# A change to a kernel

A Trainium2 kernel in Tile. Each change is traced through the code before it is run; then its result is given, and at the end why.

## The inputs

From the reference program:

~~~python
D_MODEL = 1024
BATCH = 1
SEQ = 512
DEPTH = 1
N_GROUPS_A = 8
GROUP_DIM_A = 64
WIDTH_A = N_GROUPS_A * GROUP_DIM_A
CHUNK = 128
N_HEADS_B = 8
HEAD_DIM_B = 64
WIDTH_B = N_HEADS_B * HEAD_DIM_B
MOBA_BLOCK = 256
MOBA_TOPK = 3
Q_BLOCK = 64
ROPE_THETA = 10000.0
D_FF = 2816
CONV_WIDTH = 3
DEEPNORM_ALPHA = (2.0 * DEPTH) ** 0.25
DEEPNORM_BETA = (8.0 * DEPTH) ** -0.25
LN_EPS = 1e-5
PROJ_WIDTH = 2 * WIDTH_A + 3 * WIDTH_B + 2 * D_MODEL
kernel_name = "hybrid_sgu_moba_convffn_deepnorm"
_first_inputs = setup_inputs
_narrow_inputs = setup_inputs
~~~

The reference program's inputs, by name, type and shape:

~~~text
x: float32 [1, 512, 1024]
w_in: float32 [1, 1024, 4608]
b_gate: float32 [1, 2048]
sgu_ln_g: float32 [1, 512]
sgu_ln_b: float32 [1, 512]
w_spatial: float32 [1, 8, 128, 128]
b_spatial: float32 [1, 8, 128]
w_branch_a: float32 [1, 512, 1024]
w_branch_b: float32 [1, 512, 1024]
w_out: float32 [1, 1024, 1024]
ln1_g: float32 [1, 1024]
ln1_b: float32 [1, 1024]
w_up: float32 [1, 1024, 5632]
conv_w: float32 [1, 3, 5632]
conv_b: float32 [1, 5632]
w_down: float32 [1, 2816, 1024]
ln2_g: float32 [1, 1024]
ln2_b: float32 [1, 1024]
~~~

## The kernel

This version passes the check below.

~~~python
from collections import deque
from contextlib import ExitStack
from functools import partial
import numpy as np
import concourse.bass as bass
import concourse.tile as tile
from concourse import mybir
from concourse._compat import with_exitstack
from concourse.masks import make_identity
F32 = mybir.dt.float32
F32R = mybir.dt.float32r
AF = mybir.ActivationFunctionType
ALU = mybir.AluOpType
AX = mybir.AxisListType
P = 128
S = 512
TT = S // P
D = 1024
KT = D // P
W = 512
NG = 8
NH = 8
HD = 64
HP = NH // 2
FF = 2816
NP = FF // P
ALPHA = float(2.0 ** 0.25)
EPS = 1e-5
THETA = 10000.0
CH = 1024
RAW_BUFS = 4
SPLIT_BUFS = 3
WAKE = 8
N_TOK = 5
C_GATE = 4 * N_TOK
C_BRANCH = C_GATE + 16
C_OUT = C_BRANCH + 8
C_UP = C_OUT + 8
C_DOWN = C_UP + 2 * NP
NQ = NP // 2
GROUPS = [(p, min(2, NQ - p)) for p in range(0, NQ, 2)]
TAIL = 3
NZ = 8
FIRST = [(w, g) for g in range(len(GROUPS))
         for w in (("B11", "Tq", "T3", "T2") if g < len(GROUPS) - 1 else ("T2", "B11", "T3", "Tq"))]
EARLY = {12: ("B21", 0), 16: ("B21", 1)}
LAST = [("B22", g) for g in range(TAIL, len(GROUPS))]
DOWN = []
for _n, _key in enumerate(FIRST):
    DOWN += [EARLY[_n], _key] if _n in EARLY else [_key]
DOWN += [("B21", g) for g in range(2, len(GROUPS))] + [("B22", g) for g in range(len(GROUPS))]
AT = {key: C_DOWN + i for i, key in enumerate(DOWN)}
N_CHUNKS = C_DOWN + len(DOWN)
PLAIN = {"B11": 0, "B12": 1, "B22": 2, "B21": 3}
SUMS = {"Tq": 0, "T3": 1, "T2": 2}
@with_exitstack
def decoder_layer(ctx: ExitStack, tc: tile.TileContext, wts, wd, xT, x, rope, wsp, par, sgu_gb, ln_gb, out):
    nc = tc.nc
    ctx.enter_context(tc.manual_schedule())
    const = ctx.enter_context(tc.tile_pool(name="const", bufs=1))
    big = ctx.enter_context(tc.tile_pool(name="big", bufs=18))
    ring = ctx.enter_context(tc.tile_pool(name="ring", bufs=SPLIT_BUFS))
    raws = ctx.enter_context(tc.tile_pool(name="raws", bufs=RAW_BUFS))
    t4 = ctx.enter_context(tc.tile_pool(name="t4", bufs=4))
    small = ctx.enter_context(tc.tile_pool(name="small", bufs=4))
    dram = ctx.enter_context(tc.tile_pool(name="dram", bufs=1, space=bass.MemoryType.DRAM))
    psum = ctx.enter_context(tc.tile_pool(name="psum", bufs=1, space=bass.MemoryType.PSUM))
    def unit(shape, dt, name):
        return big.tile(shape, dt, tag="u", name=name)
    def bank(i, name):
        return psum.tile([P, 512], F32, tag=f"bank{i}", name=name)
    def f32(ap):
        return ap.bitcast(F32)
    def split(hi, lo, src, sub=nc.vector):
        nc.scalar.activation(hi, src, AF.Copy)
        sub.tensor_sub(lo, src, f32(hi))
    fill = deque()
    def tick(n=1):
        for _ in range(min(n, len(fill))):
            fill.popleft()()
    def flush():
        tick(len(fill))
    prm = const.tile([P, 208], F32, name="prm")
    bg = prm[:, 0:16]
    bs = prm[:, 16:24]
    cw = prm[:, 24:24 + 132].rearrange("p (k f) -> p k f", k=3)
    cb = prm[:, 156:200]
    tabs = unit([P, 2, 4, 4, 64], F32, "tabs")
    sgb = tabs[:, 1].rearrange("p a b c -> p (a b c)")
    wt = unit([P, 2, NG, P], F32, "wt")
    raw, whl = {}, {}
    state = {"dma": 0, "split": 0}
    resident = set(range(C_OUT + 4, C_OUT + 8)) | {C_UP + 3} | {AT[key] for key in list(EARLY.values()) + LAST}
    with_chunk = {
        5: lambda: nc.sync.dma_start(tabs[:, 0], rope),
        8: lambda: nc.sync.dma_start(sgb, sgu_gb.partition_broadcast(P)),
        9: lambda: nc.sync.dma_start(wt[:, 0], wsp),
        10: lambda: nc.sync.dma_start(prm, par),
    }
    sums = dram.tile([3, P, NQ * 512], F32, name="sums")
    sum4 = dram.tile([2, P, NQ * 512], F32, name="sum4")
    fvs = dram.tile([NQ - NZ, P, 2, 3, 256], F32, name="fvs")
    x1s = dram.tile([2, P, 2 * D], F32, name="x1s")
    def source(i):
        if i < C_DOWN:
            return wts[i]
        w, g = DOWN[i - C_DOWN]
        p, n = GROUPS[g]
        at = wd[PLAIN[w]] if w in PLAIN else sums[SUMS[w]]
        return at[:, p * 512:(p + n) * 512]
    def issue(n):
        while state["dma"] < min(n, N_CHUNKS):
            i = state["dma"]
            raw[i] = raws.tile([P, CH], F32, tag="raw", name=f"raw{i}")
            if i == 0:
                for kk in range(2):
                    c = slice(kk * 512, (kk + 1) * 512)
                    nc.sync.dma_start(raw[i][:, c], wts[i][:, c])
            else:
                s = source(i)
                nc.sync.dma_start(raw[i][:, :s.shape[1]], s)
            if i in with_chunk:
                with_chunk[i]()
            state["dma"] += 1
    def split_to(n, sub=nc.vector):
        while state["split"] < min(n, N_CHUNKS):
            i = state["split"]
            issue(i + 1)
            if i in resident:
                t = unit([P, 2, CH], F32R, f"res{i}")
                h, l = t[:, 0], t[:, 1]
            else:
                h = ring.tile([P, CH], F32R, tag="wh", name=f"wh{i}")
                l = ring.tile([P, CH], F32R, tag="wl", name=f"wl{i}")
            n_c = source(i).shape[1]
            split(h[:, :n_c], l[:, :n_c], raw.pop(i)[:, :n_c], sub)
            whl[i] = (h, l)
            state["split"] += 1
            issue(i + 1 + RAW_BUFS)
    def chunk(i, ahead=3):
        split_to(i + ahead)
        return whl.pop(i)
    def mm3(ps, wh, wl, ah, al, w_moving, start, stop):
        if w_moving:
            nc.tensor.matmul(ps, ah, wh, start=start, stop=False)
            nc.tensor.matmul(ps, ah, wl, start=False, stop=False)
            nc.tensor.matmul(ps, al, wh, start=False, stop=stop)
        else:
            nc.tensor.matmul(ps, wh, ah, start=start, stop=False)
            nc.tensor.matmul(ps, wh, al, start=False, stop=False)
            nc.tensor.matmul(ps, wl, ah, start=False, stop=stop)
    def hl_tiles(name, n):
        ts = [unit([P, 2, 2, 512], F32R, f"{name}{i}") for i in range(n)]
        hi = lambda k: ts[k // 2][:, k % 2, 0]
        lo = lambda k: ts[k // 2][:, k % 2, 1]
        return ts, hi, lo
    ident = const.tile([P, P], F32, name="ident")
    make_identity(nc, ident)
    wake = bank(7, "wake")
    for i in range(WAKE):
        nc.tensor.matmul(wake[:, 0:P], ident, ident, start=True, stop=True)
    xs, xh, xl = hl_tiles("xT", KT // 2)
    xraw = [t4.tile([P, 2, 512], F32, tag="t4", name=f"xr{i}") for i in range(KT // 2)]
    nc.scalar.dma_start(xraw[0][:, 0], xT[:, 0])
    issue(1)
    nc.scalar.dma_start(xraw[0][:, 1], xT[:, 1])
    for i in range(1, KT // 2):
        nc.sync.dma_start(xraw[i], xT[:, 2 * i:2 * i + 2])
        issue(min(i + 1, RAW_BUFS))
    issue(RAW_BUFS)
    mask = const.tile([P, P], F32, name="mask")
    nc.gpsimd.memset(mask, 0.0)
    nc.gpsimd.affine_select(mask, mask, pattern=[[-1, P]], compare_op=ALU.is_ge, fill=-3.0e38,
                            base=0, channel_multiplier=1)
    mhalf = const.tile([P, TT], F32, name="mhalf")
    nc.gpsimd.memset(mhalf, -0.5)
    def first_splits():
        h = ring.tile([P, CH], F32R, tag="wh", name="wh0")
        l = ring.tile([P, CH], F32R, tag="wl", name="wl0")
        r = raw.pop(0)
        for kk in range(2):
            c = slice(kk * 512, (kk + 1) * 512)
            nc.scalar.activation(xh(kk), xraw[0][:, kk], AF.Copy)
            nc.vector.tensor_copy(h[:, c], r[:, c])
            nc.vector.tensor_sub(l[:, c], r[:, c], f32(h[:, c]))
            nc.vector.tensor_sub(xl(kk), xraw[0][:, kk], f32(xh(kk)))
        whl[0] = (h, l)
        state["split"] = 1
        issue(1 + RAW_BUFS)
    def proj_block(b, banks, hooks, done=None):
        for j in range(4):
            if b == 0:
                if j == 0:
                    first_splits()
                if j + 1 < 4:
                    split(xs[j + 1][:, :, 0], xs[j + 1][:, :, 1], xraw[j + 1])
            h, l = chunk(4 * b + j, 2 if b == 0 and j < 2 else 3)
            if j in hooks:
                hooks[j]()
            tok = lambda t: slice(t * P, (t + 1) * P)
            wc = lambda kk: slice(kk * 512, (kk + 1) * 512)
            if b == 0 and j == 0:
                for a, w in ((xh, h), (xh, l), (xl, h)):
                    for t in range(TT):
                        nc.tensor.matmul(banks[t], a(0)[:, tok(t)], w[:, wc(0)], start=(a is xh and w is h), stop=False)
            for i in range(2 * TT):
                kk, t = (i // TT, i % TT) if j < 3 else (i % 2, i // 2)
                k = 2 * j + kk
                if b == 0 and k == 0:
                    continue
                mm3(banks[t], h[:, wc(kk)], l[:, wc(kk)], xh(k)[:, tok(t)], xl(k)[:, tok(t)], True,
                    k == 0, k == KT - 1)
                tick()
                if k == KT - 1 and done:
                    done(t)
        flush()
    def whole(banks):
        return [((ps, 0, 512),) for ps in banks]
    def banks_of(name, ids):
        return [bank(i, f"{name}{t}") for t, i in enumerate(ids)]
    def rope_tile(ps, t, which, r, m):
        cosT, sinT = tabs[:, 0, 2 * which, t], tabs[:, 0, 2 * which + 1, t]
        pv, rv, mv = (z.rearrange("p (h d) -> p h d", h=NH) for z in (ps, r[:, t], m[:, t]))
        nc.vector.tensor_mul(mv[:, :, 0:32], pv[:, :, 32:64], sinT[:, None, 0:32].to_broadcast([P, NH, 32]))
        nc.vector.tensor_mul(mv[:, :, 32:64], pv[:, :, 0:32], sinT[:, None, 32:64].to_broadcast([P, NH, 32]))
        nc.vector.tensor_mul(rv, pv, cosT[:, None, :].to_broadcast([P, NH, HD]))
        nc.gpsimd.tensor_add(r[:, t], r[:, t], m[:, t])
    halves = ((slice(0, 64), slice(64, 128)), (slice(64, 128), slice(0, 64)))
    qs, kd, kl = [], [], []
    def put_q(z, tok):
        for (own, other), d in zip(halves, qs):
            nc.scalar.activation(d[own, :, tok], z[own], AF.Copy)
            nc.vector.tensor_sub(d[other, :, tok], z[own], f32(d[own, :, tok]))
    def put_k(z, tok):
        for (own, other), d, e in zip(halves, kd, kl):
            nc.scalar.activation(d[own, :, tok], z[own], AF.Copy)
            nc.vector.tensor_sub(e[own, :, tok], z[own], f32(d[own, :, tok]))
            nc.scalar.activation(d[other, :, tok], f32(d[own, :, tok]), AF.Copy)
            nc.vector.tensor_copy(e[other, :, tok], f32(e[own, :, tok]))
    def head_transpose(r, t, b, name, put):
        rv = r[:, t].rearrange("p (a k) -> p a k", a=HP)
        got = {}
        def one(hp):
            if hp == 0:
                got["ps"] = bank(b, name).rearrange("p (a k) -> p a k", a=HP)
            nc.tensor.transpose(got["ps"][:, hp], rv[:, hp], ident)
            if hp == HP - 1:
                nc.scalar.activation(rv, got["ps"], AF.Copy)
                put(rv, slice(t * P, (t + 1) * P))
        return [partial(one, hp) for hp in range(HP)]
    def rope_hooks(src, which, name, put, ids):
        r = unit([P, TT, 512], F32, f"{name}r")
        def ropes():
            m = unit([P, TT, 512], F32, f"{name}m")
            for t in range(TT):
                rope_tile(src[t], t, which, r, m)
        def transposes(ts):
            for t in ts:
                fill.extend(head_transpose(r, t, ids[t], f"{name}t{t}", put))
        return {0: ropes, 1: lambda: transposes((0, 1)), 2: lambda: transposes((2, 3))}
    units = [(hp, t) for hp in range(HP) for t in range(TT)]
    live, Y = {}, {}
    def qk(n, b0):
        hp, t = units[n]
        N = (t + 1) * P
        sc = [bank(b0 + s, f"s{n}_{s}") for s in range(2)]
        nm = small.tile([P, 2], F32, tag="nm", name=f"nm{n}")
        sm = small.tile([P, 2], F32, tag="sm", name=f"sm{n}")
        pr = t4.tile([P, 2, 512], F32, tag="t4", name=f"p{n}")
        def one():
            for s in range(2):
                q = qs[s][:, hp, t * P:(t + 1) * P]
                nc.tensor.matmul(sc[s][:, :N], q, kd[s][:, hp, :N], start=True, stop=False)
                nc.tensor.matmul(sc[s][:, :N], q, kl[s][:, hp, :N], start=False, stop=True)
            for s in range(2):
                nc.vector.tensor_add(sc[s][:, N - P:N], sc[s][:, N - P:N], mask)
                nc.vector.tensor_reduce(nm[:, s:s + 1], sc[s][:, :N], axis=AX.X, op=ALU.max, negate=True)
                nc.scalar.activation(pr[:, s, :N], sc[s][:, :N], AF.Exp, bias=nm[:, s:s + 1], accum_out=sm[:, s:s + 1])
            rc = small.tile([P, 2], F32, tag="rc", name=f"rc{n}")
            nc.vector.reciprocal(rc, sm)
            for s in range(2):
                nc.vector.tensor_scalar(pr[:, s, :N], pr[:, s, :N], rc[:, s:s + 1], None, op0=ALU.mult)
            live[n] = pr
        return [one]
    def pt(n, b0):
        hp, t = units[n]
        N = (t + 1) * P
        def one():
            ps, pr = [bank(b0 + s, f"tp{n}_{s}") for s in range(2)], live[n]
            tr = t4.tile([P, 2, 512], F32, tag="t4", name=f"pt{n}")
            for s in range(2):
                for k in range(t + 1):
                    c = slice(k * P, (k + 1) * P)
                    nc.tensor.transpose(ps[s][:, c], pr[:, s, c], ident)
                nc.scalar.activation(tr[:, s, :N], ps[s][:, :N], AF.Copy)
            live[n] = tr
        return [one]
    def av(n):
        hp, t = units[n]
        def one():
            if t == 0:
                Y[hp] = bank(2 + hp % 2, f"Y{hp}")
            tr = live.pop(n)
            for k in range(t + 1):
                for s in range(2):
                    nc.tensor.matmul(Y[hp][s * 64:s * 64 + 64, t * P:(t + 1) * P],
                                     v[:, k, (2 * hp + s) * 64:(2 * hp + s) * 64 + 64], tr[:, s, k * P:(k + 1) * P],
                                     start=(k == 0), stop=(k == t))
            if t == TT - 1:
                split(ybh(hp), ybl(hp), Y.pop(hp))
        return [one]
    kb = banks_of("k", (0, 1, 2, 3))
    proj_block(0, kb, {})
    kl.extend(unit([P, HP, S], F32R, f"kl{s}") for s in range(2))
    kd.extend(unit([P, HP, S], F32R, f"kd{s}") for s in range(2))
    qb = banks_of("q", (4, 5, 6, 7))
    proj_block(1, qb, rope_hooks(kb, 1, "k", put_k, (0, 1, 2, 3)))
    nc.gpsimd.affine_select(wt[:, 1], wt[:, 0], pattern=[[0, NG], [1, P]], compare_op=ALU.is_ge, fill=0.0,
                            base=0, channel_multiplier=-1)
    qs.extend(unit([P, HP, S], F32R, f"qs{s}") for s in range(2))
    va = banks_of("va", (0, 1, 2, 3))
    proj_block(2, va, rope_hooks(qb, 0, "q", put_q, (4, 5, 6, 7)))
    vg = unit([P, TT, W], F32, "vg")
    def v_norm():
        mv = small.tile([P, TT, 2], F32, tag="mv", name="mvA")
        rs = small.tile([P, TT], F32, tag="rs", name="rsA")
        for t in range(TT):
            nc.scalar.activation(vg[:, t], va[t], AF.Gelu)
            st = small.tile([P, 6], F32, tag="st", name=f"stA{t}")
            nc.vector.bn_stats(st, vg[:, t])
            nc.vector.bn_aggr(mv[:, t], st)
        nc.vector.tensor_scalar(rs, mv[:, :, 1], EPS, None, op0=ALU.add)
        nc.gpsimd.tensor_tensor(rs, rs, mhalf, op=ALU.pow)
        for t in range(TT):
            nc.vector.scalar_tensor_tensor(vg[:, t], vg[:, t], mv[:, t, 0:1], sgb[:, 0:W],
                                           op0=ALU.subtract, op1=ALU.mult)
            nc.vector.scalar_tensor_tensor(vg[:, t], vg[:, t], rs[:, t:t + 1], sgb[:, W:2 * W],
                                           op0=ALU.mult, op1=ALU.add)
    ua = banks_of("ua", (4, 5, 6, 7))
    proj_block(3, ua, {0: v_norm, 2: lambda: fill.extend(qk(0, 0)),
                       3: lambda: fill.extend([lambda: None] * 2 + pt(0, 2) + qk(1, 0))})
    u = unit([P, TT, W], F32, "u")
    ya, yah, yal = hl_tiles("yA", 2)
    def u_gelu():
        for t in range(TT):
            nc.scalar.activation(u[:, t], ua[t], AF.Gelu)
    def mix(i):
        ps = bank(4 + i, f"sg{i}")
        for a in range(2):
            g = 2 * i + a
            o = ps[:, a * 256:(a + 1) * 256].rearrange("p (c d) -> p c d", c=TT)
            nc.tensor.matmul(o, wt[:, 1, g], vg[:, :, g * 64:(g + 1) * 64], start=True, stop=True)
        for a in range(2):
            g = 2 * i + a
            o = ps[:, a * 256:(a + 1) * 256].rearrange("p (c d) -> p c d", c=TT)
            uu = u[:, :, g * 64:(g + 1) * 64]
            nc.vector.scalar_tensor_tensor(uu, o, bs[:, g:g + 1], uu, op0=ALU.add, op1=ALU.mult)
    yt = {}
    def ya_transpose(k, half):
        if half == 0:
            yt[k] = bank((4, 5, 6, 7)[k], f"yt{k}")
        for t in (2 * half, 2 * half + 1):
            nc.tensor.transpose(yt[k][:, t * P:(t + 1) * P], u[:, t, k * P:(k + 1) * P], ident)
        if half == 1:
            split(yah(k), yal(k), yt.pop(k))
    vb = banks_of("vb", (2, 3, 0, 1))
    v = unit([P, TT, W], F32, "v")
    def v_copy(t):
        if t < 2:
            nc.vector.tensor_copy(v[:, t], vb[t])
        else:
            nc.scalar.activation(v[:, t], vb[t], AF.Copy)
    proj_block(4, vb, {0: u_gelu, 1: lambda: fill.extend(partial(mix, i) for i in range(4)),
                       2: lambda: fill.extend(partial(ya_transpose, i // 2, i % 2) for i in range(8))}, v_copy)
    gt, yb = [], {}
    def yb_at(k, i):
        if k // 2 not in yb:
            yb[k // 2] = unit([P, 2, 2, 512], F32R, f"yB{k // 2}")
        return yb[k // 2][:, k % 2, i]
    ybh, ybl = (lambda k: yb_at(k, 0)), (lambda k: yb_at(k, 1))
    for n in range(16):
        h, l = chunk(C_GATE + n)
        ps = bank(n % 2, f"g{n}")
        slots = [[] for _ in range(KT)]
        if n < 13:
            slots[0] += qk(n + 2, 4)
        if n == 12:
            slots[6] += qk(15, 4)
        if n + 1 < 16:
            slots[3] += pt(n + 1, 6)
        slots[3] += av(n)
        for k in range(KT):
            mm3(ps, h[:, k * P:(k + 1) * P], l[:, k * P:(k + 1) * P], xh(k), xl(k), False, k == 0, k == KT - 1)
            for f in slots[k]:
                f()
        if n % 4 == 0:
            gt.append(unit([P, 4, 512], F32, f"gt{n // 4}"))
        nc.scalar.activation(gt[n // 4][:, n % 4], ps, AF.Identity, bias=bg[:, n:n + 1])
    xres = unit([P, 2, D], F32, "x01"), unit([P, 2, D], F32, "x23")
    def xt(t):
        return xres[t // 2][:, t % 2]
    lnp = unit([P, 2, D], F32, "lnp")
    mt, mh, ml = hl_tiles("m", KT // 2)
    for f in range(KT):
        h, l = chunk(C_BRANCH + f)
        ga, gb = gt[f // 4][:, f % 4], gt[2 + f // 4][:, f % 4]
        nc.scalar.activation(ga, ga, AF.Sigmoid)
        nc.scalar.activation(gb, gb, AF.Sigmoid)
        pa, pb = bank(4 + 2 * (f % 2), f"ba{f}"), bank(5 + 2 * (f % 2), f"bb{f}")
        for k in range(4):
            mm3(pa, h[:, k * P:(k + 1) * P], l[:, k * P:(k + 1) * P], yah(k), yal(k), False, k == 0, k == 3)
        for k in range(4):
            c = slice((4 + k) * P, (5 + k) * P)
            mm3(pb, h[:, c], l[:, c], ybh(k), ybl(k), False, k == 0, k == 3)
        nc.vector.tensor_mul(ga, pa, ga)
        nc.vector.tensor_mul(gb, pb, gb)
        nc.vector.tensor_add(ga, ga, gb)
        split(mh(f), ml(f), ga)
        if f == 2:
            for i in range(2):
                nc.gpsimd.dma_start(xres[i], x[:, 2 * i:2 * i + 2])
            nc.gpsimd.dma_start(lnp.rearrange("p a d -> p (a d)"), ln_gb[0].partition_broadcast(P))
    def tok_half(first, n_k, banks, ah, al, stop=True):
        for j in range(n_k // 2):
            h, l = chunk(first + j)
            for i in range(2 * TT):
                kk, t = (i // TT, i % TT) if 2 * j + 2 < n_k else (i % 2, i // 2)
                k = 2 * j + kk
                tok = slice(t * P, (t + 1) * P)
                for ps, lo, hi in banks[t]:
                    c = slice(kk * 512 + lo, kk * 512 + hi)
                    mm3(ps, h[:, c], l[:, c], ah(k)[:, tok], al(k)[:, tok], True, k == 0, stop and k == n_k - 1)
                tick()
    def residual(t, ps, lo, hi):
        nc.vector.scalar_tensor_tensor(xt(t)[:, lo:hi], xt(t)[:, lo:hi], ALPHA, ps, op0=ALU.mult, op1=ALU.add)
    def stats(t, st, i, lo, hi):
        nc.vector.bn_stats(st[:, i], xt(t)[:, lo:hi])
    def norm(t, st, i, quick):
        mv = small.tile([P, 2], F32, tag="mvl", name=f"mv{i}{t}")
        rs = small.tile([P, 1], F32, tag="rsl", name=f"rs{i}{t}")
        nc.vector.bn_aggr(mv, st.rearrange("p a b -> p (a b)"))
        nc.vector.tensor_scalar(rs, mv[:, 1:2], EPS, None, op0=ALU.add)
        nc.gpsimd.tensor_tensor(rs, rs, mhalf[:, 0:1], op=ALU.pow)
        halves = slice(0, 512), slice(512, 1024)
        for c in halves:
            nc.vector.scalar_tensor_tensor(xt(t)[:, c], xt(t)[:, c], mv[:, 0:1], lnp[:, 0, c],
                                           op0=ALU.subtract, op1=ALU.mult)
        for c in halves:
            if quick:
                nc.vector.scalar_tensor_tensor(xt(t)[:, c], xt(t)[:, c], rs, lnp[:, 1, c], op0=ALU.mult, op1=ALU.add)
            else:
                nc.scalar.activation(xt(t)[:, c], xt(t)[:, c], AF.Copy, scale=rs)
                nc.gpsimd.tensor_add(xt(t)[:, c], xt(t)[:, c], lnp[:, 1, c])
    b0 = banks_of("o0", (0, 1, 2, 3))
    tok_half(C_OUT, KT, whole(b0), mh, ml)
    split_to(C_OUT + 8)
    split_to(C_UP + 3, nc.gpsimd)
    sts = [small.tile([P, 2, 6], F32, tag="sts", name=f"st1{t}") for t in range(TT)]
    for t in range(TT):
        residual(t, b0[t], 0, 512)
        stats(t, sts[t], 0, 0, 512)
    res = [whl.pop(C_OUT + 4 + j) for j in range(4)]
    x1, x1h, x1l = hl_tiles("x1T", KT // 2)
    def x1_transpose(t):
        tok = slice(t * P, (t + 1) * P)
        got = {}
        def one(k):
            if k % 4 == 0:
                got["ps"] = bank(2 * (t % 2) + k // 4, f"xt{t}_{k // 4}").rearrange("p (b k) -> p b k", b=4)
            nc.tensor.transpose(got["ps"][:, k % 4], xt(t)[:, k * P:(k + 1) * P], ident)
            if k % 4 == 3:
                for i in (k // 2 - 1, k // 2):
                    b = 2 * (i % 2)
                    split(x1[i][:, :, 0, tok], x1[i][:, :, 1, tok], got["ps"][:, b:b + 2])
        fill.extend(partial(one, k) for k in range(KT))
    for t in range(TT):
        tok = slice(t * P, (t + 1) * P)
        ps = bank(4 + t, f"o1{t}")
        if t >= 2:
            x1_transpose(t - 2)
        for k in range(KT):
            h, l = res[k // 2]
            c = slice((k % 2) * 512, (k % 2) * 512 + 512)
            mm3(ps, h[:, c], l[:, c], mh(k)[:, tok], ml(k)[:, tok], True, k == 0, k == KT - 1)
            tick(2)
        flush()
        residual(t, ps, 512, 1024)
        stats(t, sts[t], 1, 512, 1024)
        norm(t, sts[t], 0, t >= 2)
    fu, fz, held = {}, [], {}
    def conv_ffn_tail(n, ps):
        p, odd = n // 2, n % 2
        ac = t4.tile([P, 2, 512], F32, tag="t4", name=f"cv{n}")
        fs = [s * NP + p + odd * NQ for s in range(2)]
        for s, f in enumerate(fs):
            nc.scalar.activation(ac[:, s], ps[s], AF.Identity, bias=cb[:, f:f + 1], scale=cw[:, 2, f:f + 1])
        for s, f in enumerate(fs):
            for tap, sh in ((1, 1), (0, 2)):
                nc.vector.scalar_tensor_tensor(ac[:, s, sh:], ps[s][:, :S - sh], cw[:, tap, f:f + 1], ac[:, s, sh:],
                                               op0=ALU.mult, op1=ALU.add)
        nc.scalar.activation(ac[:, 0], ac[:, 0], AF.Gelu)
        if not odd:
            held[p] = t4.tile([P, 4, 256], F32, tag="t4", name=f"sa{p}")
            nc.vector.tensor_mul(held[p][:, 2:4].rearrange("p a b -> p (a b)"), ac[:, 0], ac[:, 1])
            return
        if p < NZ:
            if p % 4 == 0:
                fz.append(unit([P, 4, 2, 256], F32, f"fz{p // 4}"))
            z = fz[p // 4][:, p % 4]
        else:
            z = ac[:, 1].rearrange("p (a b) -> p a b", a=2)
        sa = held.pop(p)
        def combine():
            nc.vector.tensor_mul(z.rearrange("p a b -> p (a b)"), ac[:, 0], ac[:, 1])
            nc.vector.tensor_sub(sa[:, 0], z[:, 0], sa[:, 2])
            nc.vector.tensor_add(sa[:, 1], sa[:, 3], sa[:, 0])
            nc.vector.tensor_sub(sa[:, 2], sa[:, 3], sa[:, 2])
            fu[p] = unit([P, 2, 4, 256], F32R, f"fu{p}")
            split(fu[p][:, 0], fu[p][:, 1], sa)
            if p >= NZ:
                return second
            return lambda: None
        def second():
            if p >= NZ:
                s4 = ac[:, 0, 0:256]
                nc.vector.tensor_sub(s4, sa[:, 1], z[:, 1])
                v2 = unit([P, 2, 3, 256], F32R, f"fvp{p}")
                split(v2[:, 0, 0:2], v2[:, 1, 0:2], z)
                split(v2[:, 0, 2], v2[:, 1, 2], s4)
                nc.sync.dma_start(fvs[p - NZ], f32(v2))
        if p == NQ - 1:
            return combine
        combine()()
    def up_banks(n):
        b = (4, 6, 0, 2)[n % 4]
        return [bank(b + s, f"up{n}_{s}") for s in range(2)]
    def up_part(ps, h, l, lo, hi):
        for k in range(KT):
            c = slice(k * P, (k + 1) * P)
            mm3(ps[:, lo:hi], h[:, c], l[:, c], x1h(k)[:, lo:hi], x1l(k)[:, lo:hi], False, k == 0, k == KT - 1)
            tick()
    stage = {}
    stage_at = {n: p for p, n in enumerate([2, 4] + list(range(3, 20, 2)))}
    stage_at = dict(zip(sorted(stage_at), range(NQ)))
    cols = lambda p: slice(p * 512, (p + 1) * 512)
    def stage_load(p):
        stage[p] = unit([P, 4, 512], F32, f"st{p}")
        nc.sync.dma_start(stage[p], wd[:, :, cols(p)].rearrange("a p c -> p a c"))
    def stage_add(p):
        s = stage[p]
        nc.vector.tensor_add(s[:, 0], s[:, 0], s[:, 1])
        nc.vector.tensor_add(s[:, 1], s[:, 1], s[:, 2])
        nc.vector.tensor_add(s[:, 2], s[:, 0], s[:, 2])
        nc.vector.tensor_add(s[:, 3], s[:, 2], s[:, 3])
    def stage_split(p):
        th = t4.tile([P, 2, 512], F32R, tag="t4", name=f"th{p}")
        split(th[:, 0], th[:, 1], stage[p][:, 3])
        stage[p] = stage[p], th
    def stage_store(p):
        s, th = stage.pop(p)
        nc.sync.dma_start(sums[:, :, cols(p)].rearrange("a p c -> p a c"), s[:, 0:3])
        nc.sync.dma_start(sum4[:, :, cols(p)].rearrange("a p c -> p a c"), f32(th))
    split_to(C_UP + 4, nc.gpsimd)
    first = [whl.pop(C_UP + i) for i in range(4)]
    up01 = [up_banks(0), up_banks(1)]
    for part in range(2):
        for j in range(2):
            for s in range(2):
                if part == 0 and s == 1 - j:
                    x1_transpose(2 + j)
                up_part(up01[j][s], *first[2 * j + s], part * 256, part * 256 + 256)
            flush()
            if part == 1 and j == 0:
                split_to(C_UP + 6)
                stage_load(0)
                conv_ffn_tail(0, up01[0])
    prev = up01[1]
    for n in range(2, NP):
        ps = up_banks(n)
        for s in range(2):
            up_part(ps[s], *chunk(C_UP + 2 * n + s), 0, S)
            if s == 0:
                if n - 2 in stage_at:
                    stage_store(stage_at[n - 2])
                if n == 3:
                    for i in range(2):
                        nc.sync.dma_start(x1s[i], xres[i].rearrange("p a d -> p (a d)"))
                if n + 1 in stage_at:
                    stage_load(stage_at[n + 1])
                conv_ffn_tail(n - 1, prev)
                if n - 1 in stage_at:
                    stage_split(stage_at[n - 1])
                if n in stage_at:
                    stage_add(stage_at[n])
        prev = ps
    split_to(C_DOWN + 3)
    combine_last = conv_ffn_tail(NP - 1, prev)
    acc = {"B11": banks_of("c1", (0, 1)), "Tq": banks_of("c5", (2, 3)), "T3": banks_of("c7", (4, 5)),
           "T2": banks_of("c6", (6, 7))}
    left = {"Tq": 0, "T2": 1, "T3": 2, "B11": 3}
    fvz, fvs4 = {}, {}
    def second_places(p):
        if p % 2 == 0:
            fvz[p // 2] = unit([P, 2, 2, 2, 256], F32R, f"fvz{p // 2}")
        if p % 4 == 0:
            fvs4[p // 4] = unit([P, 4, 2, 256], F32R, f"fvs{p // 4}")
        return fvz[p // 2][:, p % 2], fvs4[p // 4][:, p % 4]
    def second_operands(p):
        vz, vs = second_places(p)
        z = fz[p // 4][:, p % 4]
        s4 = t4.tile([P, 256], F32, tag="t4", name=f"s4_{p}")
        nc.vector.tensor_sub(s4, f32(fu[p][:, 0, 1]), z[:, 1])
        nc.vector.tensor_add(s4, f32(fu[p][:, 1, 1]), s4)
        split(vz[:, 0], vz[:, 1], z)
        split(vs[:, 0], vs[:, 1], s4)
    def load_fv(p):
        vz, vs = second_places(p)
        nc.gpsimd.dma_start(f32(vz), fvs[p - NZ, :, :, 0:2])
        nc.gpsimd.dma_start(f32(vs), fvs[p - NZ, :, :, 2])
    def second_half(w, p, hl, i):
        tok = slice(i * P, (i + 1) * P)
        if w == "B22":
            return fvs4[p // 4][:, p % 4, hl, tok]
        return fvz[p // 2][:, p % 2, hl, 1 if w == "B21" else 0, tok]
    def prod(ps, hl, kk, a, start, stop, lo=0, hi=512):
        c = slice(kk * 512 + lo, kk * 512 + hi)
        mm3(ps, hl[0][:, c], hl[1][:, c], a[0], a[1], True, start, stop)
    ring_order = [key for key in DOWN if AT[key] not in resident]
    def take(key):
        split_to(AT[key] + 1)
        n = ring_order.index(key)
        if n + 1 < len(ring_order):
            split_to(AT[ring_order[min(n + 2, len(ring_order) - 1)]] + 1)
        return whl.pop(AT[key])
    t4w = {}
    def load_t4(g):
        p0, np_ = GROUPS[g]
        if g < TAIL:
            t = unit([P, 2, CH], F32R, f"t4w{g}")
            t4w[g] = t[:, 0], t[:, 1]
        else:
            t4w[g] = [ring.tile([P, CH], F32R, tag=tag, name=f"t4{tag}{g}") for tag in ("wh", "wl")]
        for i in range(2):
            nc.gpsimd.dma_start(f32(t4w[g][i][:, :np_ * 512]), sum4[i, :, p0 * 512:(p0 + np_) * 512])
    cA, cB = slice(0, 512), slice(512, 1024)
    kept = {}
    def leave(w):
        if w == "B11":
            for i in range(2):
                nc.vector.tensor_sub(kept["T2"][:, i], kept["T2"][:, i], acc["B11"][i])
            for i in range(2):
                residual(2 + i, acc["B11"][i], 0, 512)
            return
        kept[w] = t4.tile([P, 2, 512], F32, tag="t4", name=f"kept{w}")
        for i in range(2):
            nc.scalar.activation(kept[w][:, i], acc[w][i], AF.Copy)
    seconds = (6, 8, 10, 12, 14, 16, 18, 19)
    for n, (w, g) in enumerate(FIRST):
        hl = take((w, g))
        if n == 3:
            combine_rest = combine_last()
        if n == 5:
            combine_rest()
        p0, np_ = GROUPS[g]
        for kk in range(np_):
            for i in range(2):
                a = [fu[p0 + kk][:, x, left[w], i * P:(i + 1) * P] for x in range(2)]
                prod(acc[w][i], hl, kk, a, p0 + kk == 0, p0 + kk == NQ - 1)
        if n in seconds:
            second_operands(seconds.index(n))
        if g == len(GROUPS) - 1:
            leave(w)
        if n == 15:
            xres = [None, unit([P, 2, D], F32, "x23b")]
            nc.gpsimd.dma_start(xres[1].rearrange("p a d -> p (a d)"), x1s[1])
        if n == 17:
            xres[0] = unit([P, 2, D], F32, "x01b")
            nc.gpsimd.dma_start(xres[0].rearrange("p a d -> p (a d)"), x1s[0])
        if n in (19, 20, 21):
            load_fv(NZ + n - 19)
    sts = [small.tile([P, 4, 6], F32, tag="sts2", name=f"st2{t}") for t in range(TT)]
    def stat(t, lo, hi):
        for i in range(lo // 256, hi // 256):
            stats(t, sts[t], i, 256 * i, 256 * i + 256)
    def first_half(i):
        residual(2 + i, kept["T2"][:, i], 512, 1024)
        nc.vector.tensor_sub(xt(2 + i)[:, cB], xt(2 + i)[:, cB], kept["Tq"][:, i])
    def other_half(i):
        uu, c7, c5 = (kept[w][:, i] for w in ("T2", "T3", "Tq"))
        nc.vector.tensor_sub(uu, uu, c7)
        nc.vector.scalar_tensor_tensor(xt(i)[:, cA], xt(i)[:, cA], ALPHA, uu, op0=ALU.mult, op1=ALU.subtract)
        nc.vector.tensor_sub(uu, uu, c5)
        residual(i, uu, 512, 1024)
        stat(i, 512, 1024)
    def second(w, g, hl, banks, tiles, first, last, lo=0, hi=512):
        p0, np_ = GROUPS[g]
        for kk in range(np_):
            p = p0 + kk
            for i in tiles:
                prod(banks[i], hl, kk, [second_half(w, p, x, i) for x in range(2)], p == first, p == last, lo, hi)
    def finish(t):
        norm(t, sts[t], 1, True)
        nc.sync.dma_start(out[t * P:(t + 1) * P, :], xt(t))
    G = len(GROUPS)
    head = range(TAIL)
    tail = range(TAIL, G)
    ps = banks_of("c2", (6, 7))
    for g in range(G):
        hl = take(("B21", g)) if g > 1 else whl.pop(AT["B21", g])
        second("B21", g, hl, ps, (0, 1), 0, NQ - 1)
        if g == 0:
            first_half(0)
            first_half(1)
            lnp = unit([P, 2, D], F32, "lnp2")
            nc.gpsimd.dma_start(lnp.rearrange("p a d -> p (a d)"), ln_gb[1].partition_broadcast(P))
        if g in (1, 2):
            other_half(g - 1)
            load_t4(g - 1)
    for i in range(2):
        nc.vector.tensor_add(xt(2 + i)[:, cA], xt(2 + i)[:, cA], ps[i])
        stat(2 + i, 0, 512)
    ps = banks_of("c3", (0, 1))
    for g in head:
        second("B22", g, take(("B22", g)), ps, (0, 1), 0, NQ - 1)
        split_to(AT["B22", TAIL + g] + 1)
        if g == 0:
            load_t4(2)
        load_t4(TAIL + g)
    res = [whl.pop(AT["B22", g]) for g in tail]
    for i in range(2):
        for g in tail:
            second("B22", g, res[g - TAIL], ps, (i,), 0, NQ - 1)
        nc.vector.tensor_sub(xt(2 + i)[:, cB], xt(2 + i)[:, cB], ps[i])
        stat(2 + i, 512, 1024)
        finish(2 + i)
    ps = banks_of("c4", (2, 3))
    for g in range(G):
        second("T4", g, t4w[g], ps, (0,), 0, NQ - 1)
    nc.vector.tensor_add(xt(0)[:, cA], xt(0)[:, cA], ps[0])
    stat(0, 0, 512)
    finish(0)
    for g in head:
        second("T4", g, t4w[g], ps, (1,), 0, 2 * TAIL - 1)
    nc.vector.tensor_add(xt(1)[:, cA], xt(1)[:, cA], ps[1])
    for a in range(2):
        lo, hi = 256 * a, 256 * a + 256
        pz = bank(4 + a, f"c4{a}")[:, 0:256]
        for g in tail:
            second("T4", g, t4w[g], {1: pz}, (1,), 2 * TAIL, NQ - 1, lo, hi)
        nc.vector.tensor_add(xt(1)[:, lo:hi], xt(1)[:, lo:hi], pz)
        stat(1, lo, hi)
    t = 1
    mv = small.tile([P, 2], F32, tag="mvl", name="mvz")
    rs = small.tile([P, 1], F32, tag="rsl", name="rsz")
    nc.vector.bn_aggr(mv, sts[t].rearrange("p a b -> p (a b)"))
    nc.vector.tensor_scalar(rs, mv[:, 1:2], EPS, None, op0=ALU.add)
    nc.gpsimd.tensor_tensor(rs, rs, mhalf[:, 0:1], op=ALU.pow)
    z = xt(t)
    parts = (slice(0, 512), nc.sync), (slice(512, D), nc.scalar)
    for c, _ in parts:
        nc.vector.scalar_tensor_tensor(z[:, c], z[:, c], mv[:, 0:1], lnp[:, 0, c], op0=ALU.subtract, op1=ALU.mult)
    for c, queue in parts:
        nc.vector.scalar_tensor_tensor(z[:, c], z[:, c], rs, lnp[:, 1, c], op0=ALU.mult, op1=ALU.add)
        queue.dma_start(out[t * P:(t + 1) * P, c], z[:, c])
def _rows(w, cols):
    K, n = w.shape
    return np.ascontiguousarray(w.reshape(K // P, P, n // cols, cols).transpose(2, 1, 0, 3))
def _tok_chunks(w):
    r = _rows(w, 512)
    nb, _, kt, _ = r.shape
    return r.reshape(nb, P, kt // 2, 2, 512).transpose(0, 2, 1, 3, 4).reshape(-1, P, CH)
def _feat_chunks(w):
    return _rows(w, P).reshape(-1, P, w.shape[0])
def _rope_tables():
    half = HD // 2
    inv = np.float32(THETA) ** (-np.arange(half, dtype=np.float32) / np.float32(half))
    ang = np.arange(S, dtype=np.float32)[:, None] * inv[None, :].astype(np.float32)
    cos, sin = np.cos(ang), np.sin(ang)
    cc = np.concatenate([cos, cos], 1)
    ss = np.concatenate([-sin, sin], 1)
    sc = np.float32(HD ** -0.5)
    t = np.stack([cc * sc, ss * sc, cc, ss]).astype(np.float32)
    return np.ascontiguousarray(t.reshape(4, TT, P, HD).transpose(2, 0, 1, 3))
def kernel(**inputs):
    import concourse.bacc as bacc
    from concourse.bass_utils import run_bass_kernel_spmd
    a = {k: np.asarray(v) for k, v in inputs.items()}
    w_in = a["w_in"][0]
    cuts = np.cumsum([0, W, W, W, W, W, D, D])
    uA, vA, qB, kB, vB, gA, gB = (w_in[:, cuts[i]:cuts[i + 1]] for i in range(7))
    up = a["w_up"][0]
    up = _feat_chunks(up).reshape(2, 2, NQ, P, CH).transpose(2, 1, 0, 3, 4).reshape(-1, P, CH)
    br = np.concatenate([_feat_chunks(a["w_branch_a"][0]), _feat_chunks(a["w_branch_b"][0])], axis=2)
    wts = np.concatenate([_tok_chunks(kB), _tok_chunks(qB), _tok_chunks(vA), _tok_chunks(uA), _tok_chunks(vB),
                          _feat_chunks(gA), _feat_chunks(gB), br, _tok_chunks(a["w_out"][0]), up])
    dn = a["w_down"][0].reshape(2, NQ, P, 2, 512).transpose(0, 3, 2, 1, 4).reshape(2, 2, P, NQ * 512)
    wd = np.stack([dn[0, 0], dn[0, 1], dn[1, 1], dn[1, 0]])
    x = a["x"][0]
    col = lambda v: v.reshape(-1, P).T
    par = np.concatenate([col(a["b_gate"][0]), a["b_spatial"][0].T,
                          *(col(a["conv_w"][0, k]) for k in range(3)), col(a["conv_b"][0]),
                          np.zeros((P, 8), np.float32)], axis=1)
    feeds = {
        "wts": wts,
        "wd": wd,
        "xT": x.T.reshape(KT, P, S).transpose(1, 0, 2),
        "x": x.reshape(TT, P, D).transpose(1, 0, 2),
        "rope": _rope_tables(),
        "wsp": a["w_spatial"][0].transpose(2, 0, 1),
        "par": par,
        "sgu_gb": np.concatenate([a["sgu_ln_g"][0], a["sgu_ln_b"][0]]),
        "ln_gb": np.stack([np.concatenate([a["ln1_g"][0], a["ln1_b"][0]]),
                           np.concatenate([a["ln2_g"][0], a["ln2_b"][0]])]),
    }
    feeds = {k: np.ascontiguousarray(v) for k, v in feeds.items()}
    nc = bacc.Bacc("TRN2", target_bir_lowering=False, num_devices=1)
    aps = [nc.dram_tensor(k, v.shape, mybir.dt.from_np(v.dtype), kind="ExternalInput").ap() for k, v in feeds.items()]
    o = nc.dram_tensor("y", (S, D), F32, kind="ExternalOutput").ap()
    with tile.TileContext(nc) as tc:
        decoder_layer(tc, *aps, o)
    r = run_bass_kernel_spmd(nc, [feeds], core_ids=[0])
    return r.results[0]["y"].reshape(1, S, D)
~~~

## The check

Each version is built for the chip and then run in the instruction-level simulator with its race detector on. The run must end, and the outputs must be finite and agree with the reference within bounds. A version can fail by a data race, a semaphore race, a deadlock, NaN or inf, wrong values, a read of memory that it has not written, or a refusal by the build. The simulator fills memory that was never written with NaN and refuses most reads of bytes that still belong to an earlier tile. Tile gives a tile its slot at its first write; tiles of one tag take their slots in the order in which the code first writes them, while other ready work may be reordered; a deadlock over slots is found when the kernel is built.

## Change 1, to the kernel above

~~~diff
--- before.py
+++ after.py
@@ -259,7 +259,7 @@
                 fill.extend(head_transpose(r, t, ids[t], f"{name}t{t}", put))
         return {0: ropes, 1: lambda: transposes((0, 1)), 2: lambda: transposes((2, 3))}
     units = [(hp, t) for hp in range(HP) for t in range(TT)]
-    live, Y = {}, {}
+    live, rows = {}, {}
     def qk(n, b0):
         hp, t = units[n]
         N = (t + 1) * P
@@ -286,8 +286,14 @@
         hp, t = units[n]
         N = (t + 1) * P
         def one():
-            ps, pr = [bank(b0 + s, f"tp{n}_{s}") for s in range(2)], live[n]
-            tr = t4.tile([P, 2, 512], F32, tag="t4", name=f"pt{n}")
+            ps, pr = [bank(b0 + s, f"tp{n}_{s}") for s in range(2)], live.pop(n)
+            if t == (0 if hp else 1):
+                rows[hp] = unit([P, 2048], F32, f"pt{hp}")
+            if 0 < n and t < TT - 1:
+                o = t * (t + 1) * P
+                tr = rows[hp][:, o:o + 2 * N].rearrange("p (a b) -> p a b", a=2)
+            else:
+                tr = t4.tile([P, 2, 512], F32, tag="t4", name=f"pt{n}")
             for s in range(2):
                 for k in range(t + 1):
                     c = slice(k * P, (k + 1) * P)
@@ -295,19 +301,18 @@
                 nc.scalar.activation(tr[:, s, :N], ps[s][:, :N], AF.Copy)
             live[n] = tr
         return [one]
-    def av(n):
-        hp, t = units[n]
+    def av(hp):
         def one():
-            if t == 0:
-                Y[hp] = bank(2 + hp % 2, f"Y{hp}")
-            tr = live.pop(n)
-            for k in range(t + 1):
-                for s in range(2):
-                    nc.tensor.matmul(Y[hp][s * 64:s * 64 + 64, t * P:(t + 1) * P],
-                                     v[:, k, (2 * hp + s) * 64:(2 * hp + s) * 64 + 64], tr[:, s, k * P:(k + 1) * P],
-                                     start=(k == 0), stop=(k == t))
-            if t == TT - 1:
-                split(ybh(hp), ybl(hp), Y.pop(hp))
+            y = bank(2 + hp % 2, f"Y{hp}")
+            for t in range(TT):
+                tr = live.pop(hp * TT + t)
+                for k in range(t + 1):
+                    for s in range(2):
+                        nc.tensor.matmul(y[s * 64:s * 64 + 64, t * P:(t + 1) * P],
+                                         v[:, k, (2 * hp + s) * 64:(2 * hp + s) * 64 + 64], tr[:, s, k * P:(k + 1) * P],
+                                         start=(k == 0), stop=(k == t))
+            rows.pop(hp)
+            split(ybh(hp), ybl(hp), y)
         return [one]
     kb = banks_of("k", (0, 1, 2, 3))
     proj_block(0, kb, {})
@@ -388,7 +393,8 @@
             slots[6] += qk(15, 4)
         if n + 1 < 16:
             slots[3] += pt(n + 1, 6)
-        slots[3] += av(n)
+        if n % TT == TT - 1:
+            slots[3] += av(n // TT)
         for k in range(KT):
             mm3(ps, h[:, k * P:(k + 1) * P], l[:, k * P:(k + 1) * P], xh(k), xl(k), False, k == 0, k == KT - 1)
             for f in slots[k]:
~~~

### Trace

1. The hunks, in order.
 - `live, Y = {}, {}` becomes `live, rows = {}, {}`. This is a Python name only.
 - `pt` now pops `live[n]`. It makes `rows[hp] = unit([P, 2048], F32, ...)` (pool `big`, tag `u`) at t = 0 for hp > 0 and at t = 1 for hp = 0. For 0 < n with t < 3 the output goes into that row, otherwise into a `t4` tile.
 - `av` takes hp, does all four t of a head pair into bank 2 or 3, pops four `live` entries, and then splits into `ybh(hp)`, `ybl(hp)`.
 - The gate loop calls `av(n // TT)` only at n = 3, 7, 11, 15, after `pt(n + 1, 6)` in `slots[3]`.

2. Row indices. `o = t * (t + 1) * P` gives 0, 256, 768, and the lengths `2 * N` are 256, 512, 768. The ranges are 0:256, 256:768 and 768:1536, which are disjoint and inside 2048. For n = 0 the `t4` tile is used, so the first 256 columns of row 0 are never written or read. The rearrange gives [P, 2, N], and the copy writes `tr[:, s, :N]` in full. `av` reads columns up to (t + 1) * P = N. No unwritten byte is read.

3. Names. `pt(0, 2)` is queued in projection 3 and finds `live[0]` from `qk(0, 0)`. `pt(n + 1)` in loop n finds its `pr`: qk(n + 2) ran in trip n, qk(1) in projection 3, and qk(15) at n = 12. `av(hp)` pops 4hp..4hp+3, and `pt` has stored each by trip 4hp+2. `rows.pop(hp)` always finds an entry. No key error arises.

4. PSUM. `y` is bank 2 + hp % 2. Matmuls for one t start at k = 0 and stop at k = t before the next t, on two 64-partition halves with the same 128 columns. A start clears bits but not data, and earlier t columns are already complete. The sums stay right.

5. Tag `t4`, 4 slots. pt0 is now held until av(0) at n = 3. At n = 2 after pt(3), the tiles alive are pt0, p3 (until its transposes), p4 and pt3, which is four. At n = 3, p5 takes p3's slot: pt0, pt3, p4, p5. Later heads hold only pt(4hp+3) plus two `pr` tiles. This tag fits.

6. Tag `u`, 18 slots (`bufs=18`). `unit` tiles alive throughout the attention loop:
 - xT0..3, read by every gate matmul: 4.
 - `kl`, `kd`, `qs`, read up to qk(15) at n = 12: 6.
 - `yA`, read in the branch loop: 2.
 - `v`, read by av(3): 1.
 
 That is 13. `tabs`, `wt`, `vg`, `u` and the rope tiles are finished by projection 4. Added later are `gt` at n = 0, 4, 8, 12, yB0 at av(0), and yB1 at av(2).

7. The old maximum: at n = 11 the count is 13 + gt0..2 + yB0 + yB1 = 18, exactly full. gt3 is first written at the end of n = 12, after `slots[6] += qk(15, 4)` has let six tiles go. So the passing code had no slot to spare at n = 11. How does one more tile fare?

8. First trips with rows. n = 0: 13 + gt0 + pt0 = 15. n = 3: pt1 makes 16, and yB0 makes at most 17; then pt0 is released, 16. n = 4: gt1, 17. n = 7: pt2 makes 18, then av(1) frees pt1, 17. There is no new yB, since hp = 1 uses `yb[0]`. n = 8: gt2, 18.

9. Trip n = 11, `slots[3]`. pt(12) has t = 0, hp = 3 and first writes row pt3. Alive: 13 + 3 gt + yB0 + pt2 = 18, so no slot is free. The ACT copy waits for pt2's release. pt2's last readers are the av(2) matmuls, which come after this copy in the code but on TensorE. They read rows 8..10, pt11 and `v`, all written before, and write bank 2, released by y0's split. If the build lets the queues advance separately, TensorE finishes them and pt3 takes pt2's slot. This wait alone is therefore not a certain cycle, though an allocator going strictly in code order would already stop here.

10. Next comes `split(ybh(hp), ybl(hp), y)` in av(2), the first write of yB1. Alive: 13 + gt0, gt1, gt2 + yB0 + pt3 = 18. yB1 is a nineteenth tile. Which release can come? pt3 is read until av(3) at n = 15, `v` likewise, gt and yB0 until the branch, and xT until n = 15. The only earlier release is of `qs`, `kd`, `kl`, whose last readers are qk(15)'s matmuls in trip 12, slot 6.

11. Can TensorE reach qk(15)? Gate 12 writes bank 0, evacuated at n = 10. qk(14) writes banks 4, 5 after exp(13), which precedes the av(2) split on ACT. pt(13) needs banks 6, 7 after pt(12)'s copy, also earlier. Then qk(15) writes banks 4, 5, which belong to qk(14) until its `AF.Exp` has read them. That exp comes after the yB1 copy in ACT's order. Its mask add and max on VectorE also follow the split's `tensor_sub`, which needs that copy.

12. The cycle: the yB1 copy on ACT waits for a slot of `qs`/`kd`/`kl`. Those slots wait for the qk(15) matmuls, which wait for exp(14), which waits behind the yB1 copy. ACT and VectorE are strict FIFO by the Trainium skill's PSUM page, so the chip would not step past it. Only a builder that moves exp(14) and its VectorE work ahead of the stalled split would escape. The kernel enters `tc.manual_schedule()`, which points to written order, but its implementation is not shown.

13. Remaining places. gt3 and the branch tiles come after this point. No added access lacks an order that Tile tracks, and no operand breaks an engine rule: the transposes read SBUF, ACT reads PSUM and writes SBUF F32, and TensorE reads SBUF.

14. Weighing. Indices, names, PSUM groups and `t4` hold. Tag `u` needs 19 tiles at n = 11 where 18 exist, and the only release lies behind the waiting instruction. The forecast is a slot deadlock found at build. The remaining doubt is reordering of ready ACT and VectorE work around the stalled split.

Verdict before the run: it deadlocks (chance of passing: 12 in 100).

### Result

The version deadlocked.

~~~text
DeadlockException: Deadlock detected!
Tile raw38_1856 (needed by I-1857, InstDMACopy from kernel.py::121) is waiting for a slot of tag 'raw' of pool 'raws' (bufs=4); all of that tag's slots are held by raw34_1589, raw35_1649, raw36_1710, raw37_1774.
Tile yB1_1836 (needed by I-1837, InstActivation from kernel.py::75) is waiting for a slot of tag 'u' of pool 'big' (bufs=18); all of that tag's slots are held by gt0_1110, gt1_1377, gt2_1643, kd0_283, kd1_284, kl0_281, kl1_282, pt3_1810, qs0_485, qs1_486, v_874, xT0_101, xT1_102, xT2_103, xT3_104, yA0_868, yA1_869, yB0_1303.
Tile s15_0_1864 (needed by I-1912, InstMatmult from kernel.py::273) is waiting for a slot of tag 'bank4' of pool 'psum' (bufs=1); all of that tag's slots are held by s14_0_1859.
If the tiles on a line above must be live at the same time, raise bufs= for their tag or give some of them another tag.
  line 825, in kernel: with tile.TileContext(nc) as tc:
~~~

## Trying a fix

Step 10 found it: `yB1_1836` is the nineteenth tile of tag `u` in pool `big` (bufs=18), with `pt3_1810` among the holders. Step 12's cycle matches `s15_0_1864` waiting on bank4, held by `s14_0_1859`. A repair must keep row 3 unwritten until `yB1` has its slot.

~~~diff
--- before.py
+++ after.py
@@ -288,7 +288,7 @@
         def one():
             ps, pr = [bank(b0 + s, f"tp{n}_{s}") for s in range(2)], live.pop(n)
-            if t == (0 if hp else 1):
+            if t == (0 if hp % 3 else 1):
                 rows[hp] = unit([P, 2048], F32, f"pt{hp}")
-            if 0 < n and t < TT - 1:
+            if n % 12 and t < TT - 1:
                 o = t * (t + 1) * P
                 tr = rows[hp][:, o:o + 2 * N].rearrange("p (a b) -> p a b", a=2)
~~~

At n = 11 `pt(12)` uses `t4`, whose live tiles are at most pt11, p12, p13, pt12. After pt2 goes, yB1 makes 18 in `u`. Row 3 then starts at `pt(13)` and waits for the `qk(15)` matmuls. These need only exp(14), which precedes the row copy on ScalarE, so TensorE can run ahead and release six tiles. The remaining risk is that the build handles this forward wait differently from pt3's earlier wait on pt2. Chance of passing: 88 in 100.

The patched version passed the check.

The pass confirms that `pt(12)` fits in `t4` and that row 3 can be created at `pt(13)`; it was not run on a chip. For the check, the patch cures the fault. It gives up row storage for pt12, and the row's first copy waits for the `qk(15)` matmuls. "must keep row 3 unwritten" is too strong: freeing another `u` slot would also do.

## Why change 1 failed

A tile's first write waits until a slot of its tag is free. That wait can end only if some slot's last uses do not depend on the write itself or on work queued behind it. The in-order ScalarE and VectorE queues come, in this kernel, from `tc.manual_schedule()`, under which each engine issues its instructions in the written order. The passing kernel already had all 18 slots of `u` full at n = 11, but no row tile, so yB1 fitted.

On a chip. The build stops while the instructions are being ordered, so no program exists and nothing reaches a chip.

The trace in hindsight. The forecast was right, and steps 7 and 9 to 12 decided it. The result settles the doubt in step 9: pt3 did get pt2's slot, since pt2 is not among the holders. It also settles the doubt in steps 12 and 14: nothing moved exp(14) ahead of the stalled split. The patched version shows that a row copy may wait for the qk(15) matmuls, later in the code, once exp(14) is ahead of it on ScalarE. Step 1's "after `pt(n + 1, 6)`" holds only at n = 3, 7 and 11, since trip 15 has no `pt`; nothing turned on it.

To carry over. When a change adds a tile to a tag or lengthens a tile's life, count live tiles at every first write of that tag while the tile lives. Where no slot is free, check that some slot's last uses depend neither on that write nor on work that waits behind it, directly or through another engine.
